# A change to a kernel

A Trainium2 kernel in raw Bass. Each change is traced through the code before it is run; then its result is given, and at the end why.

## The inputs

From the reference program:

~~~python
D_MODEL = 1024
BATCH = 1
SEQ = 1024
DEPTH = 1
D_MIX = D_MODEL
NSA_HEADS = 8
NSA_KV_HEADS = 2
NSA_HEAD_DIM = 64
NSA_WIDTH = NSA_HEADS * NSA_HEAD_DIM
NSA_KV_WIDTH = NSA_KV_HEADS * NSA_HEAD_DIM
CMP_LEN = 32
CMP_STRIDE = 16
CMP_HIDDEN = 2 * NSA_HEAD_DIM
SLC_BLOCK = 64
SLC_TOPN = 16
WINDOW = 512
Q_BLOCK = 128
HG_HEADS = 4
HG_KEY_DIM = 128
HG_VAL_DIM = 128
HG_WIDTH = HG_HEADS * HG_VAL_DIM
HG_CHUNK = 64
ROPE_THETA = 500000.0
ROT_DIM = NSA_HEAD_DIM // 4
D_FF = 4 * D_MODEL
EPS = 1e-6
NEG = -1e30
IN_SPLITS = (NSA_WIDTH, NSA_KV_WIDTH, NSA_KV_WIDTH, NSA_KV_WIDTH, NSA_KV_WIDTH,
             NSA_KV_WIDTH, NSA_KV_WIDTH, NSA_HEADS * 3,
             HG_HEADS * HG_KEY_DIM, HG_HEADS * HG_KEY_DIM, HG_WIDTH, HG_WIDTH)
D_IN = sum(IN_SPLITS)
kernel_name = 'hymba_nsa_hgrn2_block'
_drawn_inputs = setup_inputs
def setup_inputs(seed: int = 0) -> dict:
    key = jax.random.key(seed)
    ks = jax.random.split(key, 18)
    f32 = jnp.float32
    def w(k, shape, fan_in):
        return jax.random.normal(k, shape, f32) * fan_in ** -0.5
    def gain(k, shape):
        return 1.0 + 0.02 * jax.random.normal(k, shape, f32)
    L = DEPTH
    return {
        'x': jax.random.normal(ks[0], (BATCH, SEQ, D_MODEL), f32),
        'attn_norm': gain(ks[1], (L, D_MODEL)),
        'w_in': w(ks[2], (L, D_MODEL, D_IN), D_MODEL),
        'q_norm': gain(ks[3], (L, NSA_HEAD_DIM)),
        'k_norm': gain(ks[4], (L, NSA_HEAD_DIM)),
        'cmp_pe_k': 0.02 * jax.random.normal(ks[5], (L, CMP_LEN, NSA_HEAD_DIM), f32),
        'cmp_w1_k': w(ks[6], (L, CMP_LEN * NSA_HEAD_DIM, CMP_HIDDEN), CMP_LEN * NSA_HEAD_DIM),
        'cmp_w2_k': w(ks[7], (L, CMP_HIDDEN, NSA_HEAD_DIM), CMP_HIDDEN),
        'cmp_pe_v': 0.02 * jax.random.normal(ks[8], (L, CMP_LEN, NSA_HEAD_DIM), f32),
        'cmp_w1_v': w(ks[9], (L, CMP_LEN * NSA_HEAD_DIM, CMP_HIDDEN), CMP_LEN * NSA_HEAD_DIM),
        'cmp_w2_v': w(ks[10], (L, CMP_HIDDEN, NSA_HEAD_DIM), CMP_HIDDEN),
        'nsa_out_norm': gain(ks[11], (L, NSA_WIDTH)),
        'hgrn_lb': 0.5 * jax.random.normal(ks[12], (L + 1, HG_HEADS * HG_KEY_DIM), f32),
        'hgrn_out_norm': gain(ks[13], (L, HG_VAL_DIM)),
        'w_out': w(ks[14], (L, D_MIX, D_MODEL), D_MIX),
        'mlp_norm': gain(ks[15], (L, D_MODEL)),
        'w_mlp_in': w(ks[16], (L, D_MODEL, D_FF), D_MODEL),
        'w_mlp_out': w(ks[17], (L, D_FF, D_MODEL), D_FF),
    }
def setup_inputs(seed=0):
    import zlib
    import numpy as np
    out = dict(_drawn_inputs(seed))
    spreads = {}
    factors = {'attn_norm': 3.052,
     'q_norm': 7.249,
     'k_norm': 8.0,
     'cmp_pe_k': 47.903,
     'nsa_out_norm': 36.96,
     'hgrn_out_norm': 7.829,
     'mlp_norm': 11.148,
     'cmp_pe_v': 8.0}
    for name, (base, spread) in spreads.items():
        noise = np.random.default_rng([zlib.crc32(name.encode()), seed]).standard_normal(out[name].shape)
        drawn = base * np.exp(spread * noise) if base else spread * noise
        out[name] = __import__('jax').numpy.asarray(drawn.astype(out[name].dtype))
    for name, factor in factors.items():
        out[name] = (out[name] * factor).astype(out[name].dtype)
    return out
~~~

## The kernel

This version passes the check below. Parts that the changes do not touch are left out, as marked.

~~~python
import numpy as np
import concourse.bass as bass
from concourse import mybir
F32 = mybir.dt.float32
F32R = mybir.dt.float32r
BF16 = mybir.dt.bfloat16
I32 = mybir.dt.int32
ALU = mybir.AluOpType
ACT = mybir.ActivationFunctionType
AX = mybir.AxisListType.X
P = 128
S = 1024
D = 1024
NT = S // P
# ... lines 15 to 22 left out
HH = 4
FF = 4096
BW = 512
# ... lines 26 to 28 left out
NSAW = 1304
# ... lines 30 to 32 left out
LEVELS = [64, 32, 16, 8, 4, 2, 1]
# ... lines 34 to 36 left out
def constants():
# ... lines 38 to 42 left out
    eye = np.eye(P, dtype=np.float32)
# ... lines 44 to 52 left out
    tree = np.zeros((P, (len(LEVELS) + 1) * P), np.int32)
# ... lines 54 to 59 left out
class Steps:
    def __init__(self, sem):
        self.sem, self.base, self.n = sem, 0, 0
    def mark(self, ins):
        self.n += 1
        return ins.then_inc(self.sem, 1)
    def now(self):
        return self.base + self.n
    def wait(self, eng):
        eng.wait_ge(self.sem, self.now())
    def enter(self, trip, per):
        self.start, self.per = self.base + self.n, per
        self.base, self.n = trip * per + self.start, 0
    def leave(self, trips):
        assert self.n == self.per, (self.n, self.per)
        self.base, self.n = self.start + trips * self.per, 0
class Items:
# ... lines 77 to 83 left out
        self.per_head = len(self.items) // 2
        self.groups, self.of = [], {}
# ... lines 86 to 117 left out
        self.banks, self.before = [], []
        for j, (kind, _, _, tiles) in enumerate(self.items):
# ... lines 120 to 128 left out
    def pair(self, j):
        hh, k = divmod(j, self.per_head)
# ... lines 131 to 133 left out
    def _prep(self, hh):
        self.prep[hh] = [len(self.groups), len(self.groups) + 1]
        for half in range(2):
            self.groups.append(dict(item=None, hh=hh, half=half, n=4))
PREP_AT = 9
NEXT_AT = 27
FIRST = 10
PT_SLOTS = 10
P_SLOTS = 4
AHEAD = 3
# ... lines 144 to 151 stand in the diff
    at = {"small": 197376}
    base = (nc.sbuf_base + 31) // 32 * 32
    def sb(name, shape, dt, offset=None):
        if offset is None:
            n = 2 if dt == BF16 else 4
            for k in shape[1:]:
                n *= k
            n = (n + 31) // 32 * 32
            offset = at["small"]
            at["small"] += n
        return nc.alloc_sbuf_tensor_at(name, list(shape), dt, offset=base + offset)
# ... lines 163 to 168 left out
    NSA_AT, FM_AT, HV_AT = 90112, 131840, 164608
    nsa = sb("nsa", [P, NT, NSAW], F32, NSA_AT)
    fm = sb("hgrn_qf", [P, 2, NT, HH, P], F32, FM_AT)
    hv = sb("hgrn_vg", [P, 2, NT, HH * P], F32, HV_AT)
# ... lines 173 to 178 left out
    hsum, hrs_a, hrs_t, hrstd = (sb(n, [P, NT, 20], F32, HV_AT + 11264 + 640 * i)
                                 for i, n in enumerate(("h_sums", "h_rsqrt_a", "h_rsqrt_t", "h_rstd")))
# ... lines 181 to 185 left out
    probs = sb("probs", [P, P_SLOTS, S], F32, 65536)
    pT = sb("probs_T", [P, PT_SLOTS, BW], F32, 40960)
    masks = sb("masks", [P, 3 * P], BF16, 61440)
    cmask = sb("cmask", [P, NT * NCP], BF16, 62464)
# ... lines 190 to 209 stand in the diff
    h1_L = sb("hidden_low", [P, 4, S], F32R, NSA_AT + 16384)
    relu = sb("relu", [P, 4, BW], F32, HV_AT)
    relu2 = sb("relu_squared", [P, 4, BW], F32, HV_AT + 8192)
    junk2 = sb("squares2", [P, 2, D], F32, HV_AT + 16384)
    gain2 = sb("mlp_gain", [P, D], F32, HV_AT + 24576)
    rope = sb("rope", [P, NT, 16], F32)
    eye = sb("eye", [P, P], F32)
# ... lines 217 to 220 left out
    ssq, rs_a, rs_t, rstd = (sb(n, [P, 64], F32) for n in ("sums_of_squares", "rsqrt_a", "rsqrt_t", "rstd"))
# ... lines 222 to 236 left out
    ps = nc.alloc_psum_tensor("ps", [P, 8, BW], F32)
    ps_bf = None
    def sem(name):
        return nc.alloc_semaphore(name)
# ... lines 241 to 251 left out
    rows_ready = sem("rows_ready")
# ... lines 253 to 277 left out
    t_full = sem("t_full")
# ... lines 279 to 281 left out
    max_done = sem("max_done")
    exp_done = sem("exp_done")
    csum_done = sem("csum_done")
    pv_done = sem("pv_done")
# ... lines 286 to 313 stand in the diff
    ysum_ready = sem("ysum_ready")
    mix_step = sem("mix_step")
    res_out = sem("residual_out")
    wo_full = sem("w_out_full")
# ... lines 318 to 327 left out
    def stand_alone(eng):
        eng.sem_inc(waits_passed[eng is nc.vector])
    chunk_no = {"sp": 0, "pool": 0, "pe": 0}
    def load_chunk(eng, n, j, src, width=BW, first=False):
        if not first:
            eng.wait_ge(w_split, n + j - RING + 1)
        eng.dma_start(w_raw[:, j % RING, 0:width], src).then_inc(w_loaded[j % RING], 16)
    def split_chunk(eng, n, n4, j, width=BW, first=False):
# ... lines 336 to 342 left out
        eng.tensor_tensor(w_low[:, s, 0:width], w_raw[:, s, 0:width],
                          w_high[:, s, 0:width].bitcast(F32), ALU.subtract).then_inc(w_split, 1)
    def three_passes(out_ap, a_hl, b_hl, first, last):
        ins = None
# ... lines 347 to 387 left out
    def high_half(act, r, n, j, t):
        act.wait_ge(rowsT_done, 16 * r + n + 1)
        nc.scalar.activation(hT_slice(HT_H, j, t), bank4(n % 4), ACT.Copy).then_inc(rows_high, 1)
    def low_half(dve, r, n, j, t):
        dve.wait_ge(rows_high, 16 * r + n + 1)
        nc.vector.tensor_tensor(hT_slice(HT_L, j, t), bank4(n % 4), hT_slice(HT_H, j, t).bitcast(F32),
                                ALU.subtract).then_inc(rows_low, 1)
# ... lines 395 to 404 left out
    def cols_of(a, b):
        return [x[:, a:b] for x in norm_bufs]
    def table_for(act, func):
        act.activation(unused[:], eps[:], func)
    def root_act(act, bufs, width):
        sums, _, log, root = bufs
        n = roots["act"] = roots["act"] + 1
        act.activation(log, sums, ACT.Ln, bias=eps[:, 0:1], scale=1.0 / width).then_inc(logs_ready, 1)
        act.wait_ge(logs_ready, n)
        act.activation(root, log, ACT.Exp, scale=-0.5).then_inc(root_ready, 1)
    def root_dve(dve, bufs, width):
        n = roots["dve"] = roots["dve"] + 1
        dve.wait_ge(root_ready, n)
        sums, a, t, r = bufs
        vnorm.mark(dve.tensor_scalar(a, sums, 1.0 / width, EPS, ALU.mult, ALU.add))
        vnorm.mark(dve.tensor_tensor(t, r, r, ALU.mult))
        vnorm.wait(dve)
        vnorm.mark(dve.tensor_tensor(t, t, a, ALU.mult))
        vnorm.wait(dve)
        vnorm.mark(dve.tensor_scalar(t, t, -0.5, 1.5, ALU.mult, ALU.add))
        vnorm.wait(dve)
        vnorm.mark(dve.tensor_tensor(r, r, t, ALU.mult))
        vnorm.wait(dve)
# ... lines 428 to 437 left out
    it = Items()
    def key_stack(tensor, m):
        return tensor[:, m // 4, (m // 2) % 2, (m % 2) * BW:(m % 2 + 1) * BW]
    def stack_half(pe, m, slot, half):
        for q in range(4):
            ins = nc.tensor.transpose(ps[:, T_BANK + m % 2, q * P:(q + 1) * P],
                                      stage[:, slot, 4 * half + q, :, :].rearrange("p a d -> p (a d)"), eye[:])
        ins.then_inc(t_full, 1)
    def scores_view(j):
        w = len(it.items[j][3]) * P
        b = it.banks[j]
        return ps[:, b[0], 0:w] if w <= BW else ps[:, b[0]:b[0] + 2, 0:w // 2]
    def pt_free(eng, m, ib):
        n = it.groups[m]["ptn"] - PT_SLOTS
# ... lines 452 to 460 stand in the diff
    hgain = nsa[:, 0, KW0:KW0 + P]
    junk_mix = [nsa[:, 5 + i, KC0:KC0 + BW] for i in range(2)]
    w_in0 = w_in[0]
    blocks = [(2 * BW, TAIL), (0, BW), (BW, BW), (HQ0, BW), (HQ0 + BW, BW), (HI0, BW), (HI0 + BW, BW)]
    W_OUT_AT = 8 * len(blocks)
    MLP_AT = W_OUT_AT + 16
    with nc.Block() as block:
        @block.sync
        def _(sp):
            for t in range(NT):
                sp.dma_start(x_in[:, t, :], x[0, t * P:(t + 1) * P, :]).then_inc(x_loaded[t], 16)
            for j in range(KC):
                load_chunk(sp, 0, j, w_in0[j * P:(j + 1) * P, 2 * BW:NSAW], TAIL, first=j < RING)
            for pair, col0 in enumerate((0, HQ0, HI0)):
                if pair == 2:
                    sp.wait_ge(prep_done, 1)
                    for kv, w in enumerate((cmp_w1_k, cmp_w1_v)):
                        sp.dma_start(w1[:, kv, :, :], w[0].rearrange("(s p) h -> p s h", p=P)).then_inc(c2_loaded, 16)
                with sp.Fori(0, 2) as i:
                    n = (i + (1 + 2 * pair)) * KC
                    for j in range(KC):
                        load_chunk(sp, n, j, w_in0[j * P:(j + 1) * P, bass.ds(i * BW + col0, BW)])
            sp.wait_ge(w_used, 8 * len(blocks))
            sp.dma_start(masks[:], c_masks.bitcast(BF16)).then_inc(m_loaded, 16)
            sp.dma_start(cmask[:], c_cmask.bitcast(BF16)).then_inc(m_loaded, 16)
            sp.wait_ge(o_free, 72)
            sp.dma_start(tree[:, :, :].rearrange("p n t -> p (n t)"), c_tree).then_inc(t_loaded, 16)
            sp.dma_start(ngain, nsa_out_norm[0].partition_broadcast(P)).then_inc(g_loaded, 16)
            sp.dma_start(hgain, hgrn_out_norm[0].partition_broadcast(P)).then_inc(g_loaded, 16)
# ... lines 490 to 496 stand in the diff
            sp.wait_ge(rows_ready, 2 * NT)
            sp.dma_start(gain2[:], mlp_norm[0].partition_broadcast(P)).then_inc(g2_loaded, 16)
            with sp.Fori(0, NF) as i:
                for j in range(KC):
                    load_chunk(sp, i * 16 + MLP_AT, j, w_mlp_in[0, j * P:(j + 1) * P, bass.ds(i * BW, BW)])
                for j in range(KC):
                    half, fc = divmod(j, 4)
                    load_chunk(sp, i * 16 + MLP_AT, KC + j,
                               w_mlp_out[0, bass.ds(i * BW + fc * P, P), half * BW:(half + 1) * BW])
            for t in range(NT):
                sp.wait_ge(res_out, 16 * (NF + 1) - NT + t + 1)
                sp.dma_start(out[0, t * P:(t + 1) * P, :], x1[:, t, :]).then_inc(out_sent, 16)
            sp.wait_ge(out_sent, 16 * NT)
        @block.gpsimd
        def _(pool):
# ... lines 512 to 520 left out
            def stage_head(n, slot, src):
                pool.tensor_copy(stage[:, slot, :, :, :], src.unsqueeze(2).to_broadcast([P, NT, 2, DK])).then_inc(stage_ready, 1)
            pool.wait_ge(hid_full, 2)
            for n in range(4):
                if n >= 2:
                    pool.wait_ge(t_full, 2 * (n - 1))
                col = (KS0, KW0)[n // 2] + (n % 2) * DK
                stage_head(n, n % 2, nsa[:, :, col:col + DK])
            pool.wait_ge(t_full, 6)
            stage_head(4, 0, nsa[:, :, Q0:Q0 + DK])
            with pool.Fori(0, NG) as g:
                with pool.Fori(0, 2) as pr:
                    trip = g * 2 + pr
                    pool.wait_ge(t_full, trip * len(it.groups) + FIRST)
                    stand_alone(pool)
# ... lines 536 to 570 stand in the diff
                for j in range(16):
                    split_chunk(pool, i * 16 + MLP_AT, i * 4 + MLP_AT // RING, j)
        @block.scalar
        def _(act):
            for dst, src in ((rope[:, :, :], c_rope.rearrange("(t p) c -> p t c", p=P)), (eye[:], c_eye),
# ... lines 576 to 582 left out
                act.dma_start(dst, src).then_inc(c_loaded, 16)
# ... lines 584 to 615 left out
            act.activation(gates[:, :, :], nsa[:, :, GT0:NSAW], ACT.Sigmoid).then_inc(gates_done, 1)
# ... lines 617 to 624 left out
            act.activation(pairs[:, :, :, S // 2:], pe_rows, ACT.Copy).then_inc(smallT_out, 1)
            act.activation(lb[:, 0:2, :].rearrange("p a h -> p (a h)"), ps[:, 0, 64:64 + 2 * HH], ACT.Copy).then_inc(smallT_out, 1)
            act.wait_ge(hid_step, 3)
            act.activation(lb[:, 2:4, :], lb[:, 2:4, :], ACT.Exp).then_inc(lb_exp, 1)
# ... lines 629 to 631 left out
            for kv in range(2):
                act.wait_ge(hid_full, kv + 1)
                act.activation(cbias[:, kv:kv + 1], hid_all[kv][:, 0, CW - 1:CW], ACT.Copy).then_inc(cb_ready, 1)
# ... lines 635 to 639 left out
                if kv == 0:
                    act.activation(kc[:, :, :].rearrange("p g n -> p (g n)"), ps[:, 0, 0:P], ACT.Copy).then_inc(cmp_out, 1)
            act.wait_ge(pool_set, 2)
            for a in range(2):
                act.activation(vc[a * DK:(a + 1) * DK, a, :, :].rearrange("p g d -> p (g d)"),
                               ps[a * DK:(a + 1) * DK, 7, 0:P], ACT.Copy).then_inc(cmp_out, 1)
            for i, func in enumerate((ACT.Copy, ACT.Silu)):
                for t in range(NT):
                    evacuate(t, i + 5, hv[:, i, t, :], func)
            for m in range(8):
                act.wait_ge(t_full, m + 1)
                act.activation(key_stack(KS_H, m), ps[:, T_BANK + m % 2, :], ACT.Copy).then_inc(t_act, 1)
# ... lines 652 to 657 stand in the diff
                def prep(hh):
                    for half, m in enumerate(it.prep[hh]):
                        act.wait_ge(t_full, tb + (m + 1))
                        act.activation(QT[:, hh, half * BW:(half + 1) * BW], ps[:, T_BANK + m % 2, :], ACT.Copy).then_inc(t_act, 1)
                def exponentials(j):
                    kind, hh, t, tiles = it.items[j]
                    act.wait_ge(max_done, ib + (j + 1))
                    act.wait_ge(t_full, tb + (it.of[j - P_SLOTS][-1] + 1 if j >= P_SLOTS else 0))
                    if kind == "cmp":
                        act.activation(probs[:, j % P_SLOTS, 0:BW], cdiff[:], ACT.Exp).then_inc(exp_done, 1)
                        return
                    if j in (P_SLOTS, it.per_head + P_SLOTS):
# ... lines 670 to 675 left out
                    act.activation(o, sv, ACT.Exp, bias=negmax[:, j:j + 1],
                                   accum_out=rsums[:, hh, t, int(kind == "win"):int(kind == "win") + 1]).then_inc(exp_done, 1)
# ... lines 678 to 680 left out
                for j in range(len(it.items)):
                    if j in (PREP_AT, NEXT_AT):
                        prep(int(j == PREP_AT))
                    for m in it.of[j]:
                        if it.groups[m]["act"]:
                            act.wait_ge(t_full, tb + (m + 1))
                            pt_free(act, m, ib)
                            n = it.groups[m]["n"] * P
                            act.activation(pT[:, it.groups[m]["pt"], 0:n], ps[:, T_BANK + m % 2, 0:n], ACT.Copy).then_inc(t_act, 1)
                    if j + 2 < len(it.items):
                        exponentials(j + 2)
            with act.Fori(0, NG) as g:
# ... lines 693 to 741 stand in the diff
                    n = NT * half + t
                    act.wait_ge(res_out, n + 1)
                    if n >= 2:
                        act.wait_ge(sum2_ready, n - 1)
                    act.activation(junk2[:, t % 2, 0:BW], x1[:, t, half * BW:(half + 1) * BW], ACT.Square,
                                   accum_out=ssq2[:, half, t:t + 1]).then_inc(sum2_ready, 1)
            act.wait_ge(sums_ready, NT + 1)
            root_act(act, cols_of(48, 48 + NT), D)
            for t in range(NT):
                high_rows(act, 2, t)
            with act.Fori(0, NF) as i:
                def high(b):
                    act.wait_ge(sqd, i * 8 + (b + 1))
                    c, half = divmod(b, 2)
                    act.activation(h1_H[:, c, half * BW:(half + 1) * BW], relu2[:, b % 4, :], ACT.Copy).then_inc(h_high, 1)
# ... lines 757 to 766 left out
        def _(dve):
            dve.wait_ge(c_loaded, 16 * NCONST)
            def rows(t):
                if t >= 2:
                    dve.wait_ge(rowsT_done, 2 * (t - 1))
                dve.scalar_tensor_tensor(row[:, t % 2, :], x_in[:, t, :], rstd[:, t:t + 1], gain_row[:],
                                         ALU.mult, ALU.mult).then_inc(rows_ready, 1)
# ... lines 774 to 839 left out
            for kv in range(2):
# ... lines 841 to 844 left out
                for a in range(2):
                    ins = dve.scalar_tensor_tensor(hid2.rearrange("p (g a n) -> p g a n", g=NG, a=2)[:, :, a, 0:NCMP],
# ... lines 847 to 860 left out
            def att_dve(g, pr):
# ... lines 862 to 881 left out
                def finalize(j):
# ... lines 883 to 902 left out
                    at_.wait(dve)
                    at_.mark(dve.tensor_tensor(c, c, gates[:, t, bass.ds(head3 + 1, 2)], ALU.mult))
                    at_.wait(dve)
                    dve.wait_ge(pv_done, ib + (j + 1))
                    dve.wait_ge(o_free, i * 18 + (hh * 9 + 1))
                    o_bank = O_BANK + it.pair(j) % 2
                    at_.mark(dve.scalar_tensor_tensor(y, ps[:, o_bank, 0:DK], coef[:, hh, t, 0:1], y, ALU.mult, ALU.add))
                    at_.wait(dve)
                    dve.scalar_tensor_tensor(y, ps[:, o_bank, DK:2 * DK], coef[:, hh, t, 1:2], y, ALU.mult, ALU.add)\
                        .then_inc(o_free, 1)
                maximum(0)
                maximum(1)
                for j in range(len(it.items)):
# ... lines 916 to 920 left out
                    if kind == "cmp":
                        dve.wait_ge(exp_done, ib + (j + 1))
                        dve.tensor_reduce(cmx[:, 1, :], probs[:, j % P_SLOTS, 0:BW].rearrange("p (t n) -> p t n", n=NCP),
                                          AX, ALU.add).then_inc(csum_done, 1)
                    for m in it.of[j]:
                        if it.groups[m]["dve"]:
                            dve.wait_ge(t_full, tb + (m + 1))
                            pt_free(dve, m, ib)
                            n = it.groups[m]["n"] * P
                            dve.tensor_copy(pT[:, it.groups[m]["pt"], 0:n], ps[:, T_BANK + m % 2, 0:n]).then_inc(t_dve, 1)
# ... lines 931 to 934 left out
                finalize(len(it.items) - 1)
            with dve.Fori(0, NG) as g:
                with dve.Fori(0, 2) as pr:
# ... lines 938 to 1003 stand in the diff
                for t in range(NT):
                    if t < 7:
                        dve.wait_ge(full, count + (t + 1))
# ... lines 1007 to 1009 left out
                    dve.tensor_tensor(xs, ps[:, t, :], xs, ALU.add).then_inc(res_out, 1)
# ... lines 1011 to 1015 left out
            dve.tensor_tensor(ssq[:, 48:48 + NT], ssq2[:, 0, :], ssq2[:, 1, :], ALU.add).then_inc(sums_ready, 1)
            root_dve(dve, cols_of(48, 48 + NT), D)
            for t in range(NT):
# ... lines 1019 to 1022 left out
                dve.scalar_tensor_tensor(row2[:, t % 2, :], x1[:, t, :], rstd[:, 48 + t:49 + t], gain2[:],
                                         ALU.mult, ALU.mult).then_inc(rows_ready, 1)
# ... lines 1025 to 1027 left out
            with dve.Fori(0, NF) as i:
                def low(b):
                    dve.wait_ge(h_high, i * 8 + (b + 1))
                    c, half = divmod(b, 2)
                    cols = slice(half * BW, (half + 1) * BW)
                    dve.tensor_tensor(h1_L[:, c, cols], relu2[:, b % 4, :], h1_H[:, c, cols].bitcast(F32), ALU.subtract)\
                        .then_inc(h_low, 1)
                for b in range(8):
                    dve.wait_ge(m1_out, i * 8 + (b + 1))
                    dve.tensor_tensor(relu2[:, b % 4, :], relu[:, b % 4, :], relu[:, b % 4, :], ALU.mult).then_inc(sqd, 1)
# ... lines 1038 to 1043 left out
        def _(pe):
# ... lines 1045 to 1109 left out
            def att_pe(g, pr):
# ... lines 1111 to 1165 left out
                def transposes(j):
                    pe.wait_ge(exp_done, ib + (j + 1))
                    for m in it.of[j]:
# ... lines 1169 to 1173 left out
                        ins.then_inc(t_full, 1)
                def outputs(j):
                    kind, hh, t, tiles = it.items[j]
                    if kind == "slc" and it.pair(j) >= 2:
                        pe.wait_ge(o_free, i * 18 + it.pair_end(it.pair(j) - 2))
                    for m in it.of[j]:
                        u = it.groups[m]
                        if u["act"]:
                            pe.wait_ge(t_act, ab + u["act_after"])
                        else:
                            pe.wait_ge(t_dve, vb + u["dve_after"])
                        for q in range(u["n"]):
                            lhs = pT[:, u["pt"], q * P:(q + 1) * P]
                            if kind == "cmp":
                                for half in range(2):
                                    t2 = 2 * q + half
                                    ins = nc.tensor.matmul(ps[:, it.banks[j][0], t2 * DK:(t2 + 1) * DK], lhs,
                                                           vc[:, half, bass.ds(g, 1), :].rearrange("p a d -> p (a d)"),
                                                           start=True, stop=True)
                            else:
                                n = u["first"] + q
                                c, v0 = (DK, VW0) if kind == "win" else (0, VS0)
                                ins = nc.tensor.matmul(ps[:, O_BANK + it.pair(j) % 2, c:c + DK], lhs, nsa[:, tiles[n], bass.ds(g * DK + v0, DK)],
                                                       start=n == 0, stop=n == len(tiles) - 1)
                    ins.then_inc(pv_done, 1)
                for j in range(AHEAD):
                    scores(j)
                for j in range(len(it.items)):
# ... lines 1202 to 1205 left out
                        scores(j + AHEAD)
                    if j:
                        outputs(j - 1)
                outputs(len(it.items) - 1)
# ... lines 1210 to 1249 stand in the diff
                j, t = divmod(n, NT)
                if j:
                    pe.wait_ge(rows_ready, NT + t + 1)
                if n >= 4:
                    pe.wait_ge(rows_low, 16 + n - 3)
                for q in range(4):
                    src = hv[:, 0, t, q * P:(q + 1) * P] if j else nsa[:, t, q * P:(q + 1) * P]
                    ins = nc.tensor.transpose(ps[:, n % 4, q * P:(q + 1) * P], src, eye[:])
# ... lines 1258 to 1307 left out
~~~

## The check

Each version is built for the chip and then run in the instruction-level simulator with its race detector on. The run must end, and the outputs must be finite and agree with the reference within bounds. A version can fail by a data race, a semaphore race, a deadlock, NaN or inf, wrong values, a read of memory that it has not written, or a refusal by the build. The simulator fills memory that was never written with NaN and refuses most reads of bytes that still belong to an earlier tile. The race detector takes semaphore waits and drains, with what follows from them, as order. Queue order serves between TensorE's matmuls and transposes, except in the row-tile case below; on another engine it does not order a compute instruction's write after an earlier compute instruction's read, whatever the distance. It also counts as data races, when nothing orders them, two engines on one PSUM bank and 32-partition quadrant, reads included; two matmuls from different row tiles of one tiling mode into one bank and quadrant; and two Pool instructions in which different Q7 cores both read or both write the same 16 partitions, the cores being counted from each operand's start partition. A wait on an engine's compute instruction covers its earlier compute instructions. Most reads of SBUF or PSUM bytes last written under another tensor's name are refused, padding included.

## Change 1, to the kernel above

~~~diff
--- before.py
+++ after.py
@@ -144,8 +144,8 @@
 S_BANKS = 4
 T_BANK = 4
 O_BANK = 6
-D_SLOTS, E_SLOTS, X_SLOTS = 4, 3, 4
-A_BANKS = (0, 1, 5, 6)
+A_RING = 6
+MERGED_BY_DVE = 8 + 16
 def program(nc, x, attn_norm, w_in, q_norm, k_norm, cmp_pe_k, cmp_w1_k, cmp_w2_k, cmp_pe_v, cmp_w1_v,
             cmp_w2_v, nsa_out_norm, hgrn_lb, hgrn_out_norm, w_out, mlp_norm, w_mlp_in, w_mlp_out,
             c_rope, c_eye, c_masks, c_cmask, c_valid, c_tree, out):
@@ -190,20 +190,13 @@
     cdiff = sb("cmp_diff", [P, BW], F32, 81920)
     stage = sb("stage", [P, 2, NT, 2, DK], F32)
     hk = sb("hgrn_k", [P, NT, BW], F32, 0)
-    hlf = sb("hgrn_logf", [P, 4, 2 * BW], F32, 16384)
-    hE = sb("hgrn_exp", [P, E_SLOTS, BW], F32, 16384)
-    hK0 = sb("hgrn_k0", [P, BW], F32, 22528)
-    hX = sb("hgrn_kq", [P, X_SLOTS, BW], F32, 24576)
-    hD = sb("hgrn_diff", [P, D_SLOTS, BW], F32, 32768)
-    tree = sb("tree_masks", [P, len(LEVELS) + 1, P], I32, 40960)
-    hA = sb("hgrn_A", [P, BW], F32, 45056)
-    hQe = sb("hgrn_qe", [P, BW], F32, 47104)
-    hKd = sb("hgrn_kend", [P, BW], F32, 49152)
-    hKT = sb("hgrn_kendT", [P, BW], F32, 51200)
-    hst = sb("hgrn_state", [P, BW], F32, 53248)
-    hDe = sb("hgrn_dend", [P, BW], F32, 55296)
-    hEe = sb("hgrn_eend", [P, 2, BW], F32, 57344)
-    hone = sb("hgrn_reset", [P, 2 * BW], F32, 61440)
+    hq = sb("hgrn_q", [P, NT, BW], F32, 16384)
+    hF = [None] + [sb(f"hgrn_f{2 << l}", [P, NT * BW >> (l + 1)], F32, 32768 + 16384 - (16384 >> l)) for l in range(6)]
+    hFe = sb("hgrn_f_chunk", [P, NT * HH], F32)
+    hKT = sb("hgrn_kT", [P, NT, BW], F32, 32768)
+    hA = sb("hgrn_A", [P, NT, BW], F32, 49152)
+    tree = sb("tree_masks", [P, len(LEVELS) + 1, P], I32, 197376)
+    hst = sb("hgrn_state", [P, 2, BW], F32, 197376 + 4096)
     x1 = sb("x1", [P, NT, D], F32, FM_AT)
     row2 = sb("mixed_rows", [P, 2, D], F32, 197376)
     h1_H = sb("hidden_high", [P, 4, S], F32R, NSA_AT)
@@ -286,28 +279,22 @@
     o_free = sem("o_free")
     att_step = sem("att_step")
     t_loaded = sem("tree_masks_loaded")
-    fill_set = sem("hgrn_fill")
-    ln_done = sem("hgrn_ln")
     k_done = sem("hgrn_one_minus_f")
-    bc_done = sem("hgrn_sums")
-    d_ready = sem("hgrn_d_ready")
-    e_half = sem("hgrn_e_half")
-    e_ready = sem("hgrn_e_ready")
-    x_ready = sem("hgrn_kq_ready")
-    k0_ready = sem("hgrn_k0_ready")
+    q1_done = sem("hgrn_q_times_f")
+    q_up = sem("hgrn_q_doubled")
+    k_up = sem("hgrn_k_doubled")
+    f_up = sem("hgrn_f_doubled")
     A_full = sem("hgrn_A_full")
-    A_merged = sem("hgrn_A_merged")
-    eb_ready = sem("hgrn_exp_sums")
-    de_ready = sem("hgrn_dend_ready")
-    ee_ready = sem("hgrn_exp_end")
-    qe_ready = sem("hgrn_qe_ready")
-    kd_ready = sem("hgrn_kend_ready")
-    KT_full = sem("hgrn_kendT_full")
-    KT_ready = sem("hgrn_kendT_ready")
-    st_full = sem("hgrn_outputs_full")
+    A_dve = sem("hgrn_A_merged_by_dve")
+    A_act = sem("hgrn_A_merged_by_act")
+    KT_full = sem("hgrn_kT_full")
+    KT_ready = sem("hgrn_kT_ready")
+    KV_full = sem("hgrn_kv_full")
+    O_full = sem("hgrn_outputs_full")
     ho_out = sem("hgrn_output_out")
     st_ready = sem("hgrn_state_ready")
     st_step = sem("hgrn_state_step")
+    gt_ready = sem("hgrn_gates_scaled")
     g_loaded = sem("mix_gains_loaded")
     g2_loaded = sem("mlp_gain_loaded")
     x2_loaded = sem("x_loaded_again")
@@ -452,9 +439,21 @@
         if n >= 0:
             old = [u for u in it.groups if u.get("ptn") == n][0]
             eng.wait_ge(pv_done, ib + (old["item"] + 1))
-    def tree_halves(ap, b):
+    def flat(ap):
+        return ap.rearrange("p c x -> p (c x)")
+    def blocks_of(ap, b):
         v = ap.rearrange("p (n c) -> p n c", c=2 * b)
         return v[:, :, 0:b], v[:, :, b:2 * b]
+    def products(l, grp):
+        if l == 0:
+            return fm[:, 1, 4 * grp:4 * grp + 4, :, :].rearrange("p c h t -> p (c h t)")
+        n = NT * BW >> l
+        return hF[l][:, grp * n // 2:(grp + 1) * n // 2]
+    def products_out(l, grp):
+        n = NT * BW >> (l + 1)
+        return (hFe if l == 6 else hF[l + 1])[:, grp * n // 2:(grp + 1) * n // 2]
+    def level_unit(l, cp):
+        return 2 * NT // 2 + 4 * l + cp
     def per_head(ap):
         return ap.rearrange("p (h t) -> p h t", h=HH)
     ngain = nsa[:, 0, KC0:KC0 + BW]
@@ -490,7 +489,9 @@
             for blk in range(2):
                 for k in range(KC):
                     if blk == 0 and k == RING:
-                        sp.wait_ge(st_ready, NT + 1)
+                        sp.wait_ge(q_up, 2)
+                        sp.wait_ge(k_up, 2)
+                        sp.wait_ge(f_up, 2)
                         for t in range(NT):
                             sp.dma_start(x1[:, t, :], x[0, t * P:(t + 1) * P, :]).then_inc(x2_loaded, 16)
                     load_chunk(sp, W_OUT_AT, blk * KC + k, w_out[0, k * P:(k + 1) * P, blk * BW:(blk + 1) * BW])
@@ -536,35 +537,26 @@
                     stage_head(None, 1, nsa[:, :, bass.ds(g * 256 + pr * 128 + DK, DK)])
                     stage_head(None, 0, nsa[:, :, bass.ds(g * 256 + pr * 128 + 2 * DK, DK)])
             pool.wait_ge(o_free, 72)
-            pool.memset(hone[:], 1.0).then_inc(fill_set, 1)
-            pool.wait_ge(fill_set, 1)
-            pool.memset(hone[:].rearrange("p (n t) -> p n t", t=P)[:, :, 0:1], 0.0).then_inc(fill_set, 1)
             for n in range(4):
                 f2 = fm[:, 1, 2 * n:2 * n + 2, :, :].rearrange("p c h t -> p (c h t)")
                 pool.tensor_scalar(hk[:, 2 * n:2 * n + 2, :].rearrange("p c x -> p (c x)"), f2, -1.0, 1.0,
                                    ALU.mult, ALU.add).then_inc(k_done, 1)
-            pool.wait_ge(bc_done, 4)
-            with pool.Fori(0, NT) as c:
-                bc = fm[:, 1, bass.ds(c, 1), :, :].rearrange("p a h t -> p (a h t)")
-                k_c = hk[:, bass.ds(c, 1), :].rearrange("p a x -> p (a x)")
-                for n, b in enumerate(LEVELS):
-                    if n >= D_SLOTS:
-                        pool.wait_ge(e_ready, c * 7 + (n - D_SLOTS + 1))
-                        stand_alone(pool)
-                    v = bc.rearrange("p (n c) -> p n c", c=2 * b)
-                    pool.tensor_tensor(hD[:, n % D_SLOTS, :].rearrange("p (n c) -> p n c", c=2 * b), v,
-                                       v[:, :, b - 1:b].to_broadcast([P, BW // (2 * b), 2 * b]), ALU.subtract)\
-                        .then_inc(d_ready, 1)
-                v = per_head(bc)
-                pool.tensor_tensor(per_head(hDe[:]), v[:, :, P - 1:P].to_broadcast([P, HH, P]), v, ALU.subtract)\
-                    .then_inc(de_ready, 1)
-                pool.wait_ge(ee_ready, c + 1)
-                stand_alone(pool)
-                pool.tensor_tensor(hKd[:], k_c, hEe[:, 1, :], ALU.mult).then_inc(kd_ready, 1)
-                pool.wait_ge(eb_ready, c + 1)
-                stand_alone(pool)
-                pool.tensor_tensor(hQe[:], fm[:, 0, bass.ds(c, 1), :, :].rearrange("p a h t -> p (a h t)"), hEe[:, 0, :],
-                                   ALU.mult).then_inc(qe_ready, 1)
+            pool.wait_ge(k_done, 4)
+            for l in range(len(LEVELS)):
+                b = 1 << l
+                for grp in range(2):
+                    pool.wait_ge(A_full, level_unit(l, 2 * grp + 1) + 1)
+                    if l:
+                        pool.wait_ge(f_up, 2 * (l - 1) + grp + 1)
+                        pool.wait_ge(k_up, 2 * (l - 1) + grp + 1)
+                    k1, _ = blocks_of(flat(hk[:, 4 * grp:4 * grp + 4, :]), b)
+                    f_ = products(l, grp).rearrange("p (n c) -> p n c", c=2 if l else 2 * b)
+                    pool.tensor_tensor(k1, k1, f_[:, :, 1:2].to_broadcast([P, 2048 // (2 * b), b]), ALU.mult)\
+                        .then_inc(k_up, 1)
+            pool.wait_ge(g_loaded, 32)
+            for c in range(NT):
+                pool.tensor_tensor(per_head(hv[:, 1, c, :]), per_head(hv[:, 1, c, :]),
+                                   hgain.unsqueeze(1).to_broadcast([P, HH, P]), ALU.mult).then_inc(gt_ready, 1)
             for j in range(16):
                 split_chunk(pool, W_OUT_AT, W_OUT_AT // RING, j)
             with pool.Fori(0, NF) as i:
@@ -652,6 +644,15 @@
             for half in range(2):
                 act.wait_ge(t_full, 8 + half + 1)
                 act.activation(QT[:, 0, half * BW:(half + 1) * BW], ps[:, T_BANK + half, :], ACT.Copy).then_inc(t_act, 1)
+            def out_act(act, c):
+                act.wait_ge(O_full, c + 1)
+                act.activation(hv[:, 0, c, :], ps[:, 2 + c % 2, :], ACT.Copy).then_inc(ho_out, 1)
+                act.wait_ge(ho_out, c + 1)
+                for h in range(HH):
+                    n = NT + HH * c + h
+                    act.wait_ge(ysum_ready, n - 1)
+                    act.activation(junk_mix[n % 2][:, 0:P], hv[:, 0, c, h * P:(h + 1) * P], ACT.Square,
+                                   accum_out=ssq[:, n:n + 1]).then_inc(ysum_ready, 1)
             def att_act(g, pr):
                 i = g * 2 + pr
                 tb, ab, ib = i * len(it.groups) + FIRST, i * it.n_act + FIRST, i * len(it.items)
@@ -693,49 +694,38 @@
                 with act.Fori(0, 2) as pr:
                     att_act(g, pr)
             act.wait_ge(o_free, 72)
-            for n in range(4):
-                f2 = fm[:, 1, 2 * n:2 * n + 2, :, :].rearrange("p c h t -> p (c h t)")
-                act.activation(hlf[:, n, :], f2, ACT.Ln).then_inc(ln_done, 1)
+            table_for(act, ACT.Ln)
             for t in range(NT):
                 if t >= 2:
                     act.wait_ge(ysum_ready, t - 1)
                 act.activation(junk_mix[t % 2], nsa[:, t, 0:BW], ACT.Square, accum_out=ssq[:, t:t + 1]).then_inc(ysum_ready, 1)
             act.wait_ge(ysum_ready, NT)
             root_act(act, cols_of(0, NT), BW)
-            with act.Fori(0, NT) as c:
-                bc = fm[:, 1, bass.ds(c, 1), :, :].rearrange("p a h t -> p (a h t)")
-                for n, b in enumerate(LEVELS):
-                    act.wait_ge(d_ready, c * 7 + (n + 1))
-                    if n >= E_SLOTS:
-                        act.wait_ge(x_ready, c * 14 + 2 * (n - E_SLOTS + 1))
-                    (d1, d2), (e1, e2) = tree_halves(hD[:, n % D_SLOTS, :], b), tree_halves(hE[:, n % E_SLOTS, :], b)
-                    act.activation(e2, d2, ACT.Exp).then_inc(e_half, 1)
-                    act.activation(e1, d1, ACT.Exp, scale=-1.0).then_inc(e_ready, 1)
-                act.wait_ge(st_ready, c + 1)
-                act.activation(hK0[:], hk[:, bass.ds(c, 1), :].rearrange("p a x -> p (a x)"), ACT.Copy).then_inc(k0_ready, 1)
-                act.wait_ge(de_ready, c + 1)
-                act.activation(hEe[:, 1, :], hDe[:], ACT.Exp).then_inc(ee_ready, 1)
-                act.activation(hEe[:, 0, :], bc, ACT.Exp).then_inc(eb_ready, 1)
+            act.wait_ge(A_dve, 8)
+            for l in range(4, 7):
+                b = 1 << l
+                for cp in range(4):
+                    u = level_unit(l, cp)
+                    act.wait_ge(A_full, u + 1)
+                    src = ps[:, u % A_RING, :].rearrange("p (m n c) -> p m n c", n=P // (2 * b), c=b)
+                    dst = flat(hA[:, 2 * cp:2 * cp + 2, :]).rearrange("p (m n c) -> p m n c", n=P // (2 * b), c=2 * b)
+                    for n in range(P // (2 * b)):
+                        s0 = 2 * b * n
+                        ins = act.activation(dst[s0:s0 + b, :, n, b:2 * b], src[s0:s0 + b, :, n, :], ACT.Copy)
+                    ins.then_inc(A_act, 1)
+            for c in range(NT):
                 act.wait_ge(KT_full, c + 1)
-                act.activation(hKT[:], ps[:, 3, :], ACT.Copy).then_inc(KT_ready, 1)
-                act.wait_ge(st_full, c + 1)
-                act.activation(hv[:, 0, bass.ds(c, 1), :].rearrange("p a x -> p (a x)"), ps[:, 2, :], ACT.Copy)\
-                    .then_inc(ho_out, 1)
-            act.wait_ge(st_ready, NT + 1)
-            act.wait_ge(ho_out, NT)
-            for g in range(2):
-                table_for(act, ACT.Ln)
-                for t in range(4 * g, 4 * g + 4):
-                    for h in range(HH):
-                        n = NT + HH * t + h
-                        if n >= NT + 2:
-                            act.wait_ge(ysum_ready, n - 1)
-                        act.activation(junk_mix[n % 2][:, 0:P], hv[:, 0, t, h * P:(h + 1) * P], ACT.Square,
-                                       accum_out=ssq[:, n:n + 1]).then_inc(ysum_ready, 1)
-                act.wait_ge(ysum_ready, NT + 4 * HH * (g + 1))
-                root_act(act, cols_of(NT + 4 * HH * g, NT + 4 * HH * (g + 1)), P)
-                for n in range(4 * g, 4 * g + (4 if g == 0 else 12)):
-                    high_half(act, 1, n, *divmod(n, NT))
+                act.activation(hKT[:, c, :], ps[:, 6 + c % 2, :], ACT.Copy).then_inc(KT_ready, 1)
+                if c:
+                    out_act(act, c - 1)
+                if c == 5:
+                    act.wait_ge(ysum_ready, NT + 4 * HH)
+                    root_act(act, cols_of(NT, NT + 4 * HH), P)
+            out_act(act, NT - 1)
+            act.wait_ge(ysum_ready, NT + 8 * HH)
+            root_act(act, cols_of(NT + 4 * HH, NT + 8 * HH), P)
+            for n in range(16):
+                high_half(act, 1, n, *divmod(n, NT))
             table_for(act, ACT.Ln)
             for half in range(2):
                 for t in range(NT):
@@ -938,66 +928,85 @@
                     at_.enter(g * 2 + pr, 2 * (3 + 3 * NT))
                     att_dve(g, pr)
             at_.leave(4)
-            dve.wait_ge(fill_set, 2)
-            dve.wait_ge(t_full, FIRST + 4 * len(it.groups))
-            dve.memset(hA[:], 0.0)
-            dve.memset(hst[:], 0.0).then_inc(st_ready, 1)
+            dve.wait_ge(o_free, 72)
             for n in range(4):
-                f2 = fm[:, 1, 2 * n:2 * n + 2, :, :].rearrange("p c h t -> p (c h t)")
-                dve.wait_ge(ln_done, n + 1)
-                dve.wait_ge(k_done, n + 1)
-                dve.tensor_tensor_scan(f2, hone[:], hlf[:, n, :], 0.0, ALU.mult, ALU.add).then_inc(bc_done, 1)
-            dve.wait_ge(bc_done, 4)
+                f2, q2 = (fm[:, i, 2 * n:2 * n + 2, :, :].rearrange("p c h t -> p (c h t)") for i in (1, 0))
+                dve.tensor_tensor(flat(hq[:, 2 * n:2 * n + 2, :]), q2, f2, ALU.mult).then_inc(q1_done, 1)
+            dve.memset(hst[:, 0, :], 0.0).then_inc(st_ready, 1)
+            for c in range(NT):
+                dve.wait_ge(A_full, c + 1)
+                dve.tensor_tensor(per_head(hA[:, c, :]), per_head(ps[:, c % A_RING, :]),
+                                  eye[:].unsqueeze(1).to_broadcast([P, HH, P]), ALU.mult).then_inc(A_dve, 1)
             dve.wait_ge(t_loaded, 16)
-            root_dve(dve, cols_of(0, NT), BW)
-            dve.wait_ge(g_loaded, 32)
-            sst, mx = Steps(st_step), Steps(mix_step)
-            with dve.Fori(0, NT) as c:
-                sst.enter(c, HH - 1)
-                mx.enter(c, 2)
-                q_c = fm[:, 0, bass.ds(c, 1), :, :].rearrange("p a h t -> p (a h t)")
-                k_c = hk[:, bass.ds(c, 1), :].rearrange("p a x -> p (a x)")
-                def merge(u):
-                    dve.wait_ge(A_full, c * 8 + (u + 1))
-                    if u:
-                        dve.wait_ge(A_merged, c * 8 + u)
-                    stand_alone(dve)
-                    dve.copy_predicated(per_head(hA[:]), tree[:, u, :].unsqueeze(1).to_broadcast([P, HH, P]),
-                                        per_head(ps[:, A_BANKS[u % len(A_BANKS)], :])).then_inc(A_merged, 1)
-                for n, b in enumerate(LEVELS):
-                    dve.wait_ge(e_half, c * 7 + (n + 1))
-                    if n >= X_SLOTS:
-                        dve.wait_ge(A_full, c * 8 + (n - X_SLOTS + 1))
-                    x_, e_ = tree_halves(hX[:, n % X_SLOTS, :], b), tree_halves(hE[:, n % E_SLOTS, :], b)
-                    dve.tensor_tensor(x_[1], tree_halves(q_c, b)[1], e_[1], ALU.mult).then_inc(x_ready, 1)
-                    dve.wait_ge(e_ready, c * 7 + (n + 1))
-                    dve.tensor_tensor(x_[0], tree_halves(k_c, b)[0], e_[0], ALU.mult).then_inc(x_ready, 1)
-                    if n >= 2:
-                        merge(n - 2)
-                for u in range(5, 8):
-                    merge(u)
-                gt = hv[:, 1, bass.ds(c, 1), :].rearrange("p a x -> p (a x)")
-                mx.mark(dve.tensor_tensor(per_head(gt), per_head(gt), hgain.unsqueeze(1).to_broadcast([P, HH, P]), ALU.mult))
-                y = nsa[:, bass.ds(c, 1), 0:BW].rearrange("p a x -> p (a x)")
-                mx.mark(dve.scalar_tensor_tensor(y, y, rstd[:, bass.ds(c, 1)], ngain, ALU.mult, ALU.mult))
-                dve.wait_ge(st_full, c + 1)
+            mx = Steps(mix_step)
+            def y_rows(t):
+                y = nsa[:, t, 0:BW]
+                mx.mark(dve.scalar_tensor_tensor(y, y, rstd[:, t:t + 1], ngain, ALU.mult, ALU.mult))
+            for l in range(len(LEVELS)):
+                b = 1 << l
+                for grp in range(2):
+                    dve.wait_ge(A_full, level_unit(l, 2 * grp + 1) + 1)
+                    if l:
+                        dve.wait_ge(f_up, 2 * (l - 1) + grp + 1)
+                        dve.wait_ge(q_up, 2 * (l - 1) + grp + 1)
+                    else:
+                        dve.wait_ge(q1_done, 4)
+                    _, q2 = blocks_of(flat(hq[:, 4 * grp:4 * grp + 4, :]), b)
+                    f_ = products(l, grp).rearrange("p (n c) -> p n c", c=2)
+                    fb = f_ if l else f_
+                    dve.tensor_tensor(q2, q2, fb[:, :, 0:1].to_broadcast([P, 2048 // (2 * b), b]), ALU.mult)\
+                        .then_inc(q_up, 1)
+                    dve.tensor_tensor(products_out(l, grp).unsqueeze(2), f_[:, :, 0:1], f_[:, :, 1:2], ALU.mult).then_inc(f_up, 1)
+                    if l < 4:
+                        for cp in range(2 * grp, 2 * grp + 2):
+                            u = level_unit(l, cp)
+                            dve.wait_ge(A_dve, u - 3)
+                            stand_alone(dve)
+                            dst = flat(hA[:, 2 * cp:2 * cp + 2, :]).rearrange("p (m n c) -> p m n c", n=P // (2 * b), c=2 * b)
+                            msk = tree[:, 6 - l, :].rearrange("p (n c) -> p n c", c=2 * b)[:, :, b:2 * b]
+                            dve.copy_predicated(dst[:, :, :, b:2 * b], msk.unsqueeze(1).to_broadcast([P, 8, P // (2 * b), b]),
+                                                ps[:, u % A_RING, :].rearrange("p (m n c) -> p m n c", n=P // (2 * b), c=b))\
+                                .then_inc(A_dve, 1)
+                    elif l == 4 and grp == 0:
+                        root_dve(dve, cols_of(0, NT), BW)
+                        dve.wait_ge(g_loaded, 32)
+                    elif l > 4:
+                        for t in range(2):
+                            y_rows(4 * (l - 5) + 2 * grp + t)
+            sst = Steps(st_step)
+            def state(c):
+                dve.wait_ge(KV_full, c + 1)
+                dve.wait_ge(st_ready, c + 1)
+                if c:
+                    dve.wait_ge(O_full, c)
                 for h in range(HH):
                     cols = slice(h * P, (h + 1) * P)
-                    ins = dve.scalar_tensor_tensor(hst[:, cols], hst[:, cols], hEe[:, 0, (h + 1) * P - 1:(h + 1) * P],
-                                                   ps[:, 4, cols], ALU.mult, ALU.add)
+                    ins = dve.scalar_tensor_tensor(hst[:, (c + 1) % 2, cols], hst[:, c % 2, cols], hFe[:, HH * c + h:HH * c + h + 1],
+                                                   ps[:, c % 2, cols], ALU.mult, ALU.add)
                     ins.then_inc(st_ready, 1) if h == HH - 1 else sst.mark(ins)
-            sst.leave(NT)
-            mx.leave(NT)
-            mx.wait(dve)
-            for g in range(2):
-                root_dve(dve, cols_of(NT + 4 * HH * g, NT + 4 * HH * (g + 1)), P)
-                for t in range(4 * g, 4 * g + 4):
-                    o = hv[:, 0, t, :]
-                    mx.mark(dve.tensor_tensor(per_head(o), per_head(o), rstd[:, NT + HH * t:NT + HH * (t + 1)].unsqueeze(2)
-                                              .to_broadcast([P, HH, P]), ALU.mult))
-                    low_half(dve, 1, t, 0, t)
+            def out_rows(t):
+                o = hv[:, 0, t, :]
+                mx.mark(dve.tensor_tensor(per_head(o), per_head(o), rstd[:, NT + HH * t:NT + HH * (t + 1)].unsqueeze(2)
+                                          .to_broadcast([P, HH, P]), ALU.mult))
+                if t >= 4:
+                    low_half(dve, 1, 2 * (t - 4), 0, 2 * (t - 4))
+                mx.wait(dve)
+                dve.wait_ge(gt_ready, t + 1)
+                dve.tensor_tensor(o, o, hv[:, 1, t, :], ALU.mult).then_inc(rows_ready, 1)
+                if t >= 4:
+                    low_half(dve, 1, 2 * (t - 4) + 1, 0, 2 * (t - 4) + 1)
+            dve.wait_ge(f_up, 14)
+            for c in range(NT):
+                state(c)
+                if c == 6:
+                    root_dve(dve, cols_of(NT, NT + 4 * HH), P)
                     mx.wait(dve)
-                    dve.tensor_tensor(o, o, hv[:, 1, t, :], ALU.mult).then_inc(rows_ready, 1)
+                    out_rows(0)
+            for t in range(1, 4):
+                out_rows(t)
+            root_dve(dve, cols_of(NT + 4 * HH, NT + 8 * HH), P)
+            for t in range(4, NT):
+                out_rows(t)
             for t in range(NT):
                 low_half(dve, 1, NT + t, 1, t)
             def add_banks(full, count, used, half):
@@ -1210,40 +1219,66 @@
             with pe.Fori(0, NG) as g:
                 with pe.Fori(0, 2) as pr:
                     att_pe(g, pr)
-            pe.wait_ge(bc_done, 4)
-            with pe.Fori(0, NT) as c:
-                def product(u, lhs, rhs):
-                    for h in range(HH):
-                        ins = nc.tensor.matmul(ps[:, A_BANKS[u % len(A_BANKS)], h * P:(h + 1) * P], lhs(h), rhs(h),
-                                               start=True, stop=True)
+            def product(u, c, m0, w, rhs):
+                for h in range(HH):
+                    ins = nc.tensor.matmul(ps[:, u % A_RING, (m0 + h) * w:(m0 + h + 1) * w], hk[:, c, h * P:(h + 1) * P], rhs(h),
+                                           start=True, stop=True)
+                return ins
+            for c in range(NT):
+                if c % 2 == 0:
+                    pe.wait_ge(k_done, c // 2 + 1)
+                if c >= A_RING:
+                    pe.wait_ge(A_dve, c - A_RING + 1)
+                product(c, c, 0, P, lambda h: fm[:, 0, c, h, :]).then_inc(A_full, 1)
+            for l in range(len(LEVELS)):
+                b = 1 << l
+                for cp in range(4):
+                    u = level_unit(l, cp)
+                    if l == 0:
+                        pe.wait_ge(q1_done, cp + 1)
+                    elif cp % 2 == 0:
+                        pe.wait_ge(q_up, 2 * (l - 1) + cp // 2 + 1)
+                        pe.wait_ge(k_up, 2 * (l - 1) + cp // 2 + 1)
+                    old = u - A_RING + 1
+                    if old > MERGED_BY_DVE:
+                        pe.wait_ge(A_act, old - MERGED_BY_DVE)
+                    else:
+                        pe.wait_ge(A_dve, old)
+                    for c in range(2 * cp, 2 * cp + 2):
+                        ins = product(u, c, 4 * (c % 2), P // 2,
+                                      lambda h: blocks_of(hq[:, c, h * P:(h + 1) * P], b)[1])
                     ins.then_inc(A_full, 1)
-                for n in range(len(LEVELS)):
-                    pe.wait_ge(x_ready, c * 14 + 2 * (n + 1))
-                    if n >= len(A_BANKS):
-                        pe.wait_ge(A_merged, c * 8 + (n - len(A_BANKS) + 1))
-                    x_ = [hX[:, n % X_SLOTS, h * P:(h + 1) * P] for h in range(HH)]
-                    product(n, lambda h: x_[h], lambda h: x_[h])
-                pe.wait_ge(k0_ready, c + 1)
-                pe.wait_ge(A_merged, c * 8 + (8 - len(A_BANKS)))
-                product(7, lambda h: hK0[:, h * P:(h + 1) * P],
-                        lambda h: fm[:, 0, bass.ds(c, 1), h, :].rearrange("p a t -> p (a t)"))
-                pe.wait_ge(kd_ready, c + 1)
+            def kT(c):
+                if c % 4 == 0:
+                    pe.wait_ge(k_up, 12 + c // 4 + 1)
+                    pe.wait_ge(q_up, 12 + c // 4 + 1)
+                if c >= 2:
+                    pe.wait_ge(KT_ready, c - 1)
                 for h in range(HH):
-                    ins = nc.tensor.transpose(ps[:, 3, h * P:(h + 1) * P], hKd[:, h * P:(h + 1) * P], eye[:])
+                    ins = nc.tensor.transpose(ps[:, 6 + c % 2, h * P:(h + 1) * P], hk[:, c, h * P:(h + 1) * P], eye[:])
                 ins.then_inc(KT_full, 1)
-                pe.wait_ge(KT_ready, c + 1)
-                pe.wait_ge(qe_ready, c + 1)
-                pe.wait_ge(A_merged, c * 8 + 8)
+            def outputs(c):
                 pe.wait_ge(st_ready, c + 1)
-                v = [hv[:, 0, bass.ds(c, 1), h * P:(h + 1) * P].rearrange("p a x -> p (a x)") for h in range(HH)]
+                if c >= 2:
+                    pe.wait_ge(ho_out, c - 1)
                 for h in range(HH):
                     cols = slice(h * P, (h + 1) * P)
-                    nc.tensor.matmul(ps[:, 2, cols], hA[:, cols], v[h], start=True, stop=False)
-                    nc.tensor.matmul(ps[:, 2, cols], hQe[:, cols], hst[:, cols], start=False, stop=True)
+                    nc.tensor.matmul(ps[:, 2 + c % 2, cols], hA[:, c, cols], hv[:, 0, c, cols], start=True, stop=False)
+                    ins = nc.tensor.matmul(ps[:, 2 + c % 2, cols], hq[:, c, cols], hst[:, c % 2, cols], start=False, stop=True)
+                ins.then_inc(O_full, 1)
+            kT(0)
+            pe.wait_ge(A_act, 12)
+            for c in range(NT):
+                if c + 1 < NT:
+                    kT(c + 1)
+                pe.wait_ge(KT_ready, c + 1)
+                if c >= 2:
+                    pe.wait_ge(st_ready, c)
                 for h in range(HH):
                     cols = slice(h * P, (h + 1) * P)
-                    ins = nc.tensor.matmul(ps[:, 4, cols], hKT[:, cols], v[h], start=True, stop=True)
-                ins.then_inc(st_full, 1)
+                    ins = nc.tensor.matmul(ps[:, c % 2, cols], hKT[:, c, cols], hv[:, 0, c, cols], start=True, stop=True)
+                ins.then_inc(KV_full, 1)
+                outputs(c)
             pe.wait_ge(st_ready, NT + 1)
             pe.wait_ge(ho_out, NT)
             for n in range(2 * NT):
~~~

### Trace

1. Hunks in order.
- Constants: `A_RING = 6`, `MERGED_BY_DVE = 24`.
- Buffers: the exponent scratch goes. `hq` 16384..32768, `hF[1..6]` 32768..48896, `hKT` 32768..49152, `hA` 49152..65536, `hFe` in the small area, `tree` 197376, `hst` 201472.
- Semaphores: a new set.
- Helpers: `blocks_of`, `products`, `products_out`, `level_unit`.
- SP: the x1 reload waits on `q_up`, `k_up`, `f_up` >= 2.
- Pool: `hk` scaling per level, gate gain.
- ACT: `out_act`, level 4..6 copies into `hA`, `hKT`.
- DVE: diagonal, level scaling, merges for levels 0..3, state, output rows.
- PE: diagonal, level products in banks 0..5, kT in 6 and 7, KV in 0 and 1, outputs in 2 and 3.

2. Space. `hF[l+1]` starts at 49152 - (16384>>l). hF[1] is 32768, 8192 bytes; hF[2] is 40960, 4096; hF[6] is 48640, 256 bytes, ending at 48896. None overlap each other, and all stay below `hA`. The only growth is `hFe`, 32 floats. The small total cannot be formed from the printed lines.

3. `tree` and `hst` appear to lie on `stage`, whose two slots are 4096 bytes each. Can a late transpose still read them? The next-head transposes come at `NEXT_AT` = 27, before the last PE outputs. DVE waits `pv_done` before its last `o_free`, and SP and DVE both wait 72. The removed `t_full` wait is thus replaced. `hst[:,0]` is memset and `hst[:,1]` is written by `state(0)` before `outputs(1)` reads it.

4. Arithmetic. `hq` starts as q*f. Level 0 gives q_i f_i k_(i-1), which is the right product. Then second-half q takes the first half's product and first-half k takes the second's. For l = 0, `products` holds 2048 values, or 1024 pairs, matching 2048/(2b). For l = 6 it holds 32, or 16 pairs, and `products_out` gives 16 per group in `hFe`, indexed HH*c+h. The mask `6 - l` selects b = 1<<l in `LEVELS`. There is no division, so products can only shrink. The diagonal write covers all of `hA`, so the removed memset is not missed.

5. The ring. Unit u = 8+4l+cp uses bank u%6 and waits on unit u-6.
- Unit 8 waits `A_dve` 3, unit 2 being the former user of bank 2.
- Unit 29 waits `A_dve` 24.
- Unit 30 has old = 25 and waits `A_act` 1.
- Unit 35 waits `A_act` 6.
DVE merges run in unit order, the last giving 24. PE through unit 9+4l needs at most `A_dve` 4+4l, while the previous level has already given 8+4l. No cycle arises.

6. `hk` and `hq` against PE. Pool at level l, group grp waits `A_full` level_unit(l, 2grp+1)+1, so chunks 4grp..4grp+3 have been read. At l = 3, grp 0 that is 22. PE at unit 24 waits `q_up` 7 and `k_up` 7, exactly level 3, group 0. Those waits order the operands in both directions.

7. Do merges and copies into `hA` stay apart? DVE at l = 3, grp 0 issues the `q_up` 7 multiply, then the `f_up` product, and only then the merges of units 20 and 21, which give `A_dve` 21 and 22. PE for unit 24 waits `q_up` 7, `k_up` 7 and, with old = 19, `A_dve` 19. None of these contains unit 20's merge. Pool's `k_up` 7 waits `A_full` 22, `f_up` 5 and `k_up` 5, which adds nothing later.

8. ACT for unit 24 has passed `act.wait_ge(A_dve, 8)` and `act.wait_ge(A_full, u + 1)` = 25. It writes `dst[s0:s0+b, :, n, b:2*b]` in chunks 0 and 1. For n = 0 that is partitions 0..15, columns 16..31 of each head. Unit 20's `dve.copy_predicated(dst[:, :, :, b:2 * b], ...)` has b = 8 and spans all partitions and columns 8..15, 24..31 and so on of the same chunks. Columns 24..31 on partitions 0..15 are in both outputs.

9. Does another wait close it? ACT's earlier `root_act` waits only on its own `logs_ready`, and the `ysum_ready` waits are its own. `A_dve` 8 covers only the diagonal writes. Reaching unit 20 needs `A_dve` 21, which no path gives. Units 26 and 22 repeat it: PE waits `q_up` 8 and `A_dve` 21, while unit 22's merge gives 23. The mask is false at the shared elements, so values probably survive, but the output pattern names those bytes on both engines. The Trainium skill does not say how a predicated write is counted. The code itself orders DVE merges into the same chunks with `dve.wait_ge(A_dve, u - 3)`, though their masks are disjoint too. The cross-engine pair has no such wait.

10. `hKT` over `hF`. `hKT[:,7]` covers 47104..49152, including hF[4..6]. The f product reading hF[6] comes after `q_up` 14, so kT's own waits would not cover it. `kT(7)` is issued after `outputs(5)`, which waits `st_ready` 6, given by `state(4)` after `dve.wait_ge(f_up, 14)`. Closed.

11. State and banks. KV at c >= 2 waits `st_ready` c, given by `state(c-2)`, which read that bank. `state(1)` rewrites `hst[:,0]` after `O_full` 1. Bank 2+c%2 is reused after `ho_out` c-1. Banks 0..3 come after `A_act` 12. ACT replaces `hv[:,0,c]` only after `O_full` c+1, which covers the KV matmul as well.

12. Reload and output rows. `q_up` 2 follows `A_full` 12, so the diagonal reads of `fm` have ended; `k_up` 2 and `f_up` 2 cover the other half. At t = 4..7 DVE takes low halves 0..7 in pairs. PE unit n = 4 needs one low half, and ACT's four banks suffice. At c = 5 ACT has squared chunks 0..4, so `ysum_ready` 24 is reachable.

13. Weighing: ring, levels, state and overlays close. The merge of unit 20 against ACT's copy of unit 24 stays open on every schedule, since it is a missing order rather than a late event. The forecast is a data race on `hA`, the doubt being whether predicated writes count by their whole pattern.

Verdict before the run: it fails with a data race (chance of passing: 27 in 100).

### Result

The version failed with a data race.

~~~text
RaceCondition: Single-core race (core 0)
WRITE(hgrn_A_88) without proper synchronization with prior op WRITE(hgrn_A_88) which is DVE instruction #772, but this WRITE is only synchronized with DVE instructions through #770.
Prior Instruction I-3442 : DVE CopyPredicated out=[dt.float32@hgrn_A_88_set+8:[[4096, 128], [16, 64], [1, 8]]] in=[dt.int32@tree_masks_89_set+392:[[1024, 128], [0, 8], [16, 8], [1, 8]], dt.float32@ps_set+1024:[[4096, 128], [1, 512]]]  update:S[hgrn_A_merged_by_dve]++1
Current Instruction I-2018 : ACT Activation wait:S[hgrn_A_full]>=25 out=[dt.float32@hgrn_A_88_set+16:[[4096, 16], [128, 8], [1, 16]]] in=[dt.float32@ps_set:[[4096, 16], [64, 8], [1, 16]], 0, 1, 0] func=ActivationFunctionType.Copy 
~~~

## Trying a fix

Steps 8 and 9 found this: DVE #772, a `CopyPredicated` on `hgrn_A_88` with runs of 8, is unit 20's merge; the ACT `Activation` behind `hgrn_A_full` >= 25 is unit 24's copy. A repair must make level 4's copies wait for `A_dve` at `u - 3`, 21 to 24.

~~~diff
--- before.py
+++ after.py
@@ -707,4 +707,6 @@
                 for cp in range(4):
                     u = level_unit(l, cp)
+                    if l == 4:
+                        act.wait_ge(A_dve, u - 3)
                     act.wait_ge(A_full, u + 1)
                     src = ps[:, u % A_RING, :].rearrange("p (m n c) -> p m n c", n=P // (2 * b), c=b)
~~~

Units 24 to 27 now wait for merges 20 to 23 of the same chunks, and later ACT copies inherit count 24. Those merges need PE only through unit 23, whose bank waits are on `A_dve`, and `q_up`, `k_up`, `f_up` do not wait for these copies, so no cycle arises. ACT's copies at levels 4 to 6 name disjoint rows or columns. The remaining doubt is a second fault in the state or output-row phase, or in left-out overlays. Chance of passing: 77 in 100.

The patched version passed the check.

The pass confirms that level 4's copies lacked the order, and the added waits cure the fault; the patched version was not run on a chip. The cause's "A repair must make level 4's copies wait" at `u - 3` is too strong: one wait for 24 before the loop would also do. The try's sentence that `q_up`, `k_up` and `f_up` do not wait for these copies holds for the counts that the merges need, but not for all: `q_up` 12, `k_up` 12 and `f_up` 12 wait for `A_full` 32, and PE's unit 31 waits for `A_act` 2. No cycle follows, since no merge needs those counts. The patch gives up only the overlap of each such copy with DVE's work up to its chunks' merge. `act.wait_ge(A_dve, 8)` is now redundant; no other place needs mending.

## Why change 1 failed

The deciding rule comes from the message: a predicated copy counts as a write over its whole output pattern, so another engine's write there needs a semaphore order, whatever the mask. The change brought in this pair. Before it, `dve.copy_predicated` made all merges into `hA`, each after a chunk's first waiting for the one before through `A_merged`; ACT wrote none of it.

The lines that fill the masks are left out; if each mask is true only in the blocks of its own level, as the plain copies' blocks suggest, it is false on the shared elements. Whether the chip leaves such elements untouched or writes old values back stays open here, so harm on a chip is unclear.

The trace in hindsight. The forecast was right. Step 8 found the pair, and steps 7 and 9 the missing order. The recount refines the count: `q_up` 7 also covers DVE's earlier merges, so unit 24 inherits `A_dve` 20, one short of 21. For unit 26, `q_up` 8 likewise brings 22, against 23 for unit 22. Two pairs were not listed: unit 25 has 20 against 22 for unit 21, and unit 27 has 22 against 24 for unit 23.

The result settles the doubt in step 13: the checker counts a predicated write by its whole pattern. Step 2 left the small area's total open; the patched version, which shares that layout, shows that it builds. The trace named no second fault, and the run of the patched version showed none.

To carry over. When merges into one buffer are split between a predicated copy on one engine and plain copies on another, compare whole output patterns, not masks. Then check that waits, direct or inherited, order every overlapping pair across the two engines; where the plain copy comes second, they must reach the count given by the last predicated copy that overlaps it.
